# A change to a kernel

A Trainium2 kernel in raw Bass. Each change is traced through the code before it is run; then its result is given, and at the end why.

## The inputs

From the reference program:

~~~python
D_MODEL = 1024
BATCH = 1
SEQ = 1024
DEPTH = 1
DEC_BATCH = 8
DEC_SEQ = 1
PAST_LEN = 2048
PAGE_SIZE = 128
N_HEADS = 4
QK_NOPE = 128
QK_ROPE = 64
V_DIM = 128
Q_RANK = 384
KV_RANK = 256
ATTN_WIDTH = N_HEADS * V_DIM
CONV_WIDTH = D_MODEL - ATTN_WIDTH
CONV_GROUPS = 4
CONV_K = 3
D_MIX = ATTN_WIDTH + CONV_WIDTH
D_IN = Q_RANK + KV_RANK + QK_ROPE + 3 * CONV_WIDTH
PEER_HEADS = 8
PEER_KEYS = 128
PEER_EXPERTS = PEER_KEYS * PEER_KEYS
PEER_DK = 256
PEER_TOPK = 16
PEER_CHUNK = 128
Q_BLOCK = 128
ROPE_THETA = 10000.0
EPS = 1e-6
SM_SCALE = (QK_NOPE + QK_ROPE) ** -0.5
kernel_name = "hymba_mla_shortconv_peer_step"
_drawn_inputs = setup_inputs
def setup_inputs(seed: int = 0) -> dict:
    key = jax.random.key(seed)
    ks = jax.random.split(key, 32)
    n_pages = PAST_LEN // PAGE_SIZE
    in_use = DEC_BATCH * n_pages
    n_pool = in_use + max(1, in_use // 4)
    f32 = jnp.float32
    def nrm(k, shape, scale):
        return jax.random.normal(k, shape, f32) * scale
    def gain(k, shape):
        return 1.0 + 0.02 * jax.random.normal(k, shape, f32)
    page_table = jax.random.permutation(ks[5], n_pool)[:in_use].reshape(DEC_BATCH, n_pages).astype(jnp.int32)
    return {
        "x_prompt": nrm(ks[0], (BATCH, SEQ, D_MODEL), 1.0),
        "x_sample": nrm(ks[1], (DEC_BATCH, DEC_SEQ, D_MODEL), 1.0),
        "cache_ckv": nrm(ks[2], (DEPTH, n_pool, PAGE_SIZE, KV_RANK), 1.0),
        "cache_krope": nrm(ks[3], (DEPTH, n_pool, PAGE_SIZE, QK_ROPE), 1.0),
        "state_conv": nrm(ks[4], (DEPTH, DEC_BATCH, CONV_K - 1, CONV_WIDTH), 1.0),
        "page_table": page_table,
        "g_mix_norm": gain(ks[6], (DEPTH, D_MODEL)),
        "w_in": nrm(ks[7], (DEPTH, D_MODEL, D_IN), D_MODEL ** -0.5),
        "g_q": gain(ks[8], (DEPTH, Q_RANK)),
        "w_uq": nrm(ks[9], (DEPTH, Q_RANK, N_HEADS, QK_NOPE + QK_ROPE), Q_RANK ** -0.5),
        "g_kv": gain(ks[10], (DEPTH, KV_RANK)),
        "w_uk": nrm(ks[11], (DEPTH, KV_RANK, N_HEADS, QK_NOPE), KV_RANK ** -0.5),
        "w_uv": nrm(ks[12], (DEPTH, KV_RANK, N_HEADS, V_DIM), KV_RANK ** -0.5),
        "conv_w": nrm(ks[13], (DEPTH, CONV_K, CONV_WIDTH), CONV_K ** -0.5),
        "g_attn_out": gain(ks[14], (DEPTH, ATTN_WIDTH)),
        "g_conv_out": gain(ks[15], (DEPTH, CONV_WIDTH)),
        "w_o": nrm(ks[16], (DEPTH, D_MIX, D_MODEL), D_MIX ** -0.5),
        "g_ffn_norm": gain(ks[17], (DEPTH, D_MODEL)),
        "w_query": nrm(ks[18], (DEPTH, D_MODEL, PEER_HEADS * PEER_DK), D_MODEL ** -0.5),
        "sub_keys": nrm(ks[19], (DEPTH, 2, PEER_KEYS, PEER_DK // 2), (PEER_DK // 2) ** -0.5),
        "expert_u": nrm(ks[20], (DEPTH, PEER_EXPERTS, D_MODEL), D_MODEL ** -0.5),
        "expert_v": nrm(ks[21], (DEPTH, PEER_EXPERTS, D_MODEL), 0.5),
        "g_final": gain(ks[22], (D_MODEL,)),
    }
def setup_inputs(seed=0):
    import zlib
    import numpy as np
    out = dict(_drawn_inputs(seed))
    spreads = {}
    factors = {'g_q': 2.844,
     'g_attn_out': 30.939,
     'g_conv_out': 24.453,
     'g_final': 22.617,
     'g_ffn_norm': 16.142}
    for name, (base, spread) in spreads.items():
        noise = np.random.default_rng([zlib.crc32(name.encode()), seed]).standard_normal(out[name].shape)
        drawn = base * np.exp(spread * noise) if base else spread * noise
        out[name] = __import__('jax').numpy.asarray(drawn.astype(out[name].dtype))
    for name, factor in factors.items():
        out[name] = (out[name] * factor).astype(out[name].dtype)
    return out
~~~

## The kernel

This version passes the check below. Parts that the changes do not touch are left out, as marked.

~~~python
from collections import namedtuple
from contextlib import ExitStack
import concourse.bass as bass
from concourse import mybir
F32 = mybir.dt.float32
U32 = mybir.dt.uint32
I32 = mybir.dt.int32
ALU = mybir.AluOpType
ACT = mybir.ActivationFunctionType
AX = mybir.AxisListType
P = 128
D = 1024
DC = D // P
SEQ = 1024
TILES = SEQ // P
SB = 8
# ... lines 17 to 19 left out
H = 4
NOPE = 128
ROPE = 64
QR = 384
KV = 256
CW = 512
D_IN = QR + KV + ROPE + 3 * CW
PH = 8
KEYS = 128
TOPK = 16
SLOTS = PH * TOPK
EPS = 1e-6
SCALE = float(NOPE + ROPE) ** -0.5
# ... lines 33 to 43 left out
G = 4
GROUPS = SLOTS // G
RING = 2 * G
# ... lines 47 to 85 stand in the diff
        def sb(name, shape, dt=F32):
            return ctx.enter_context(nc.sbuf_tensor(name, shape, dt))
        on = namedtuple("Events", EVENTS)(*[ctx.enter_context(nc.semaphore(n)) for n in EVENTS])
# ... lines 89 to 93 left out
        F = [ctx.enter_context(nc.psum_tensor(f"front{i}", [P, 512], F32)) for i in range(6)]
        ident = sb("ident", [P, P])
        ones = sb("ones", [P, P])
        rot = sb("rot", [ROPE, ROPE])
        low_keys = sb("low_keys", [P, 512])
# ... lines 99 to 109 left out
        ckv_rows = sb("ckv_rows", [P, TILES, KV])
        ckvT = sb("ckvT", [P, 2, SEQ])
        krT = sb("krT", [ROPE, SEQ])
# ... lines 113 to 116 left out
        pick_cur = sb("pick_cur", [P, SLOTS], U32)
        pick_next = sb("pick_next", [P, SLOTS], U32)
        gate_cur = sb("gate_cur", [P, SLOTS])
        gate_next = sb("gate_next", [P, SLOTS])
        dots = sb("dots", [P, SLOTS])
        gelu = sb("gelu", [P, SLOTS])
        wgt = sb("wgt", [P, SLOTS])
# ... lines 124 to 132 left out
        q_ro = sb("q_ro", [ROPE, H, P])
# ... lines 134 to 147 left out
        picked_ab = sb("picked_ab", [P, 2, PH, TOPK])
        W = [work[:, k * D:(k + 1) * D] for k in range(5)]
        y_t = W[3]
        zb = W[0][:, 512:1024].rearrange("p (c t) -> p c t", c=4)
# ... lines 152 to 158 stand in the diff
        mix_raw, o_lat = mo[:, 0, :], mo[:, 1, :]
        cand = mo[:, :, :].rearrange("p a b -> p (a b)")
        prompt_keys = [ckv_rows[:, :, :], ckvT[:, :, :].rearrange("p c (n r) -> p (c n) r", r=KV)]
# ... lines 162 to 176 left out
        q_lat = all_rows[:, D:2 * D].rearrange("p (c h t) -> p c h t", c=2, h=H)
        q_lat_s = all_rows[:, 3 * 512:3 * 512 + 2 * H * SB].rearrange("p (c h t) -> p c h t", c=2, h=H)
        def small_col(n, w=1, rows=P):
            return small[0:rows, n:n + w]
        (C_SS, C_MS, C_Y, C_T, C_SS2, C_MS2, C_Y2, C_T2, C_SS3, C_MS3, C_Y3, C_T3, C_MAX, C_NMAX,
         C_L, C_RL) = range(16)
        C_PM, C_GM, C_PL, C_PLS, C_LIM = 16, 20, 24, 28, 32
        C_GS, C_GR = 40, 48
        def after(eng, sem, value):
            if isinstance(value, int) and value <= 0:
                return
            eng.wait_ge(sem, value)
        def waited(eng):
            eng.nop(nofuse=True)
        class Own:
            def __init__(self, eng, sem, base):
                self.eng, self.sem, self.base, self.n = eng, sem, base, 0
            def __call__(self, ins, held=False):
                self.n += 1
                ins.then_inc(self.sem, 1)
# ... lines 197 to 204 stand in the diff
            def load_x(f, T, row=0):
                after(sp, on.x1_kept, f)
                waited(sp)
                src = a["x_prompt"][0, bass.ds(row, P), :] if T == P else a["x_sample"].rearrange("b s d -> (b s) d")
# ... lines 209 to 220 left out
            def load_rope(f, T, row=0):
                after(sp, on.q_roped, f)
                waited(sp)
                sp.dma_start(cos_t[:, 0:T], a["c_rope"][0, :, bass.ds(row, T)]).then_inc(on.rope_loaded, 16)
                sp.dma_start(sin_t[:, 0:T], a["c_rope"][1, :, bass.ds(row, T)]).then_inc(on.rope_loaded, 16)
            def load_w(f, k):
                after(sp, on.w_used, f * PIECES + k - WR + 1)
# ... lines 228 to 234 stand in the diff
                    if k == 2:
                        load_rope(f, T, row)
# ... lines 237 to 247 left out
            sp.dma_start(stage_sub.rearrange("p (c n) -> p c n", c=2),
                         a["sub_keys"][0].rearrange("c k d -> k c d")).then_inc(on.sub_loaded, 16)
            sp.dma_start(low_keys[:], a["c_low"].partition_broadcast(P)).then_inc(on.gains_loaded, 16)
            sp.dma_start(g_ffn[:], a["g_ffn_norm"][0].partition_broadcast(P)).then_inc(on.gains_loaded, 16)
# ... lines 252 to 258 stand in the diff
                                     max_val=a["cache_ckv"].shape[1] - 1)
                for dst, src in what:
                    sp.dma_start(dst, a[src][0, bass.ds(page, 1)].rearrange("a k r -> k (a r)"))\
# ... lines 262 to 277 left out
            for b in range(1, SB):
                if b >= 2:
                    sp.wait_ge(on.page_pv, b - 1)
                for n in range(NPAGES):
# ... lines 282 to 288 stand in the diff
                if t == XN2_PLACE:
                    sp.wait_ge(on.u_free, TILES * SLOTS + RING)
                sp.dma_start(SPREAD[t], a["scratch"][t].partition_broadcast(P)).then_inc(on.srow_loaded, 16)
            sp.wait_ge(on.kv_stored, (TILES + 1) * 2 * 16)
# ... lines 293 to 295 left out
        def _(pe):
# ... lines 297 to 313 left out
            def proj_lat(f, T):
                xT = W[4]
                pe.wait_ge(on.xn_kept, f + 1)
                for k in range(3):
                    w = weights(f, k)
                    for m in range(2 * k, min(2 * k + 2, 5)):
                        dst = F[2][:, m * T:(m + 1) * T] if m < 3 else F[3][:, (m - 3) * T:(m - 2) * T]
# ... lines 321 to 324 left out
            def latent_norm(f, T):
# ... lines 326 to 334 left out
            def kv_rows(f, T):
# ... lines 336 to 357 left out
            def q_proj(f, T):
# ... lines 359 to 370 left out
            def q_latent(f, T):
# ... lines 372 to 382 left out
            def head_start(f, h):
# ... lines 384 to 386 left out
                    pe.wait_ge(on.q_roped, f + 1)
                    pe.wait_ge(on.kv_cols_kept, f + 1)
# ... lines 389 to 416 stand in the diff
                pe.wait_ge(on.zb_kept, f + 1)
# ... lines 418 to 423 left out
            def mix_norm(f, T):
# ... lines 425 to 429 left out
            def mix_out(f, T):
                pe.wait_ge(on.mix_normed, f + 1)
                for j in range(N_OUT):
                    w = weights(f, N_IN + j)
                    dst = F[2 + j // 2][0:T, (j % 2) * 256:(j % 2) * 256 + 256]
# ... lines 435 to 438 left out
            def ffn_turn(f, T):
# ... lines 440 to 545 left out
            def stage(f, T, name, n):
                if name == "turn":
                    turn_in(f, T)
                elif name == "latent":
                    proj_lat(f, T)
                elif name == "latent_norm":
                    latent_norm(f, T)
                elif name == "kv_rows":
                    kv_rows(f, T)
                elif name == "z_in":
                    z_group(f, T, 3, 3)
                elif name == "z_gate":
                    z_group(f, T, 5, 4)
                elif name == "conv":
                    conv_gate(f, T)
                elif name == "q_proj":
                    q_proj(f, T)
                elif name == "q_latent":
                    q_latent(f, T)
                elif name == "head":
                    if n > 0:
                        head_end(f, n - 1)
                    if n < H:
                        head_start(f, n)
                    if n > 0:
                        head_values(f, n - 1)
                elif name == "pages":
                    pages_stage(f, n)
                elif name == "attn":
                    attn_out(f, T)
                elif name == "mix_norm":
                    mix_norm(f, T)
                elif name == "mix_out":
                    mix_out(f, T)
                elif name == "ffn_turn":
                    ffn_turn(f, T)
                elif name == "query":
                    if n > 0:
                        query_end(f, T, n - 1)
# ... lines 585 to 604 stand in the diff
                for h in range(H):
                    for c in range(2):
                        last = nc.tensor.transpose(acc[:, h // 2, (h % 2) * KV + c * P:(h % 2) * KV + (c + 1) * P],
                                                   stage_uk[:, c * 512 + h * P:c * 512 + (h + 1) * P], ident[:])
                last.then_inc(on.uk_turned, 1)
            def turn_keys():
# ... lines 611 to 620 left out
                pe.wait_ge(on.uq_loaded, 16)
                pe.wait_ge(on.uv_loaded, 16)
# ... lines 623 to 629 stand in the diff
                elif name == "kv_rows":
# ... lines 631 to 637 stand in the diff
            pe.wait_ge(on.acc_free, TILES)
            for half in range(2):
                nc.tensor.matmul(acc[0:SB, half, :], ident[0:SB, 0:SB], x1_next[0:SB, half * 512:half * 512 + 512],
# ... lines 641 to 649 left out
        def _(act):
# ... lines 651 to 653 left out
            def stage(own, f, T, name, n):
# ... lines 655 to 665 left out
                elif name == "kv_rows":
                    act.wait_ge(on.kv_turned, f + 1)
# ... lines 668 to 675 stand in the diff
                        nc.scalar.copy(krT[:, bass.ds(f * P, P)], kr_t[:, 1, :]).then_inc(on.kv_cols_kept, 1)
                        ckv_out, kr_out = out["new_ckv_prompt"][0, 0, bass.ds(f * P, P)], out["new_krope_prompt"][0, 0, bass.ds(f * P, P)]
                    else:
                        nc.scalar.copy(page_s[0:1, 0:1], ones[0:1, 0:1]).then_inc(on.kv_rows_kept, 1)
# ... lines 680 to 701 left out
                elif name == "q_latent":
                    act.wait_ge(on.qlat_projected, f + 1)
                    for c in range(2):
                        last = nc.scalar.copy((q_lat if T == P else q_lat_s)[:, c, :, :], F[3 + c][:, 0:4 * T].rearrange("p (h t) -> p h t", h=H))
# ... lines 706 to 716 stand in the diff
                        nc.scalar.copy(o_lat.rearrange("p (c h t) -> p c h t", c=2, h=H)[:, :, n - 1, :],
                                       F[4][:, 0:2 * P].rearrange("p (c t) -> p c t", c=2)).then_inc(on.olat_kept, 1)
                elif name == "pages":
# ... lines 720 to 741 left out
                elif name == "query":
                    if n > 0:
                        act.wait_ge(on.key_scores_made, f * PH + n)
                        after(act, on.top_keys_done, f * PH + n - 1)
                        nc.scalar.copy(keys_s[0:T].rearrange("p c k -> p (c k)"), F[1][0:T, 0:2 * KEYS])\
                            .then_inc(on.key_scores_kept, 1)
# ... lines 748 to 756 stand in the diff
            def diag_group(it, g):
                act.wait_ge(on.w_made, it * GROUPS + g + 1)
                act.wait_ge(on.v_free, RING + it * SLOTS + (g - 1) * G)
                for s in range(g * G, (g + 1) * G):
                    nc.scalar.activation(diag[:, s % RING, :], ident2[:], ACT.Copy, scale=wgt[:, s:s + 1]).then_inc(on.diag_made, 1)
# ... lines 762 to 768 stand in the diff
                nc.scalar.activation(total, total, ACT.Square, accum_out=small_col(C_SS3, 1, T)).then_inc(on.acc_free, 1)
            def scale_start(own, it, T):
                act.wait_ge(on.y_ms, it + 1)
                rsqrt_start(own, small_col(C_Y3, 1, T), small_col(C_MS3, 1, T)).then_inc(on.y_rs, 1)
            def store(it, T):
                act.wait_ge(on.y_made, it + 1)
                dst = out["y_prompt"][0, bass.ds(it * P, P)] if T == P else out["y_sample"].rearrange("b s d -> (b s) d")
                act.dma_start(dst, y_t[0:T, :]).then_inc(on.y_stored, 16)
            def lead(it):
                gelu_group(it, 0)
# ... lines 779 to 815 stand in the diff
        @block.vector
        def _(dve):
# ... lines 818 to 844 left out
            def latents(own, f, T):
# ... lines 846 to 858 left out
                for c in range(5):
                    dst = W[1][:, c * T:(c + 1) * T] if c < 3 else ck_t[:, c - 3, 0:T]
# ... lines 861 to 871 left out
            def conv(own, f, T):
# ... lines 873 to 883 left out
            def q_rope(own, f, T):
# ... lines 885 to 892 left out
                v.tensor_tensor(q_ro[:, :, 0:T], q_ro[:, :, 0:T], t, ALU.add).then_inc(on.q_roped, 1)
            def head_start(own, f, h):
                n = f * H + h
                if h == 0:
# ... lines 897 to 916 stand in the diff
                    dve.wait_ge(on.s_new_made, 1)
# ... lines 918 to 951 left out
            def mix_norm(own, f, T):
# ... lines 953 to 962 left out
            def mix_out(own, f, T):
# ... lines 964 to 970 left out
            def ffn_norm(own, f, T):
# ... lines 972 to 991 left out
            def query(own, f, T, h):
# ... lines 993 to 997 left out
                dve.wait_ge(on.top_keys_done, f * PH + h + 1)
                grid = [T, TOPK, TOPK]
                scores = cand[0:T, h * 256:(h + 1) * 256]
                own(v.tensor_tensor(scores.rearrange("p (a b) -> p a b", a=TOPK), sv[0:T, h, 0, :].unsqueeze(2).to_broadcast(grid),
# ... lines 1002 to 1016 stand in the diff
                own(v.tensor_copy(pos_f[0:T, :, hs], pos_ab[0:T, :, hs]))
                for c in range(2):
                    own(v.tensor_tensor(hit[0:T], pos_f[0:T, c, hs].unsqueeze(3).to_broadcast(grid),
# ... lines 1020 to 1043 stand in the diff
                elif name == "turn":
                    keep_turned(f, T)
                elif name == "latent":
                    square_latents(f, T)
                elif name == "latent_norm":
                    latents(own, f, T)
                elif name == "z_gate":
                    conv_in(own, f, T)
                elif name == "conv":
                    conv(own, f, T)
                elif name == "q_latent":
                    q_rope(own, f, T)
                elif name == "head":
                    if n > 0:
                        head_end(own, f, n - 1)
                    if n < H:
                        head_start(own, f, n)
                elif name == "pages":
                    pages_stage(own, n)
                elif name == "attn":
                    square_mix(f, T)
                elif name == "mix_norm":
                    mix_norm(own, f, T)
                elif name == "mix_out":
                    mix_out(own, f, T)
                elif name == "ffn_norm":
                    ffn_norm(own, f, T)
                elif name == "ffn_turn":
                    keep_ffn_turned(f, T)
                elif name == "query":
# ... lines 1074 to 1107 stand in the diff
                mean(small_col(C_MS3, 1, T), small_col(C_SS3, 1, T), D).then_inc(on.y_ms, 1)
            def finalize(own, it, T):
                dve.wait_ge(on.y_ms, it + 1)
                dve.wait_ge(on.y_rs, it + 1)
                sharpen(own, small_col(C_MS3, 1, T), small_col(C_Y3, 1, T), small_col(C_T3, 1, T))
# ... lines 1113 to 1162 stand in the diff
                    dve.wait_ge(on.vec_kept, 1)
                elif name == "latent":
                    dve.wait_ge(on.uk_turned, 1)
# ... lines 1166 to 1168 left out
                elif name == "z_in":
                    dve.wait_ge(on.sub_turned, 1)
                    own(v.tensor_copy(sub_keysT[:].rearrange("p c k -> p (c k)"), acc[:, 0, 0:2 * KEYS]))
                    dve.wait_ge(on.state_turned, 1)
# ... lines 1173 to 1188 stand in the diff
                v.tensor_tensor_reduce(u_ring[:, t, :], u_ring[:, t, :], SPREAD[t], 1.0, 0.0, ALU.mult, ALU.add,
                                       dots[:, t:t + 1]).then_inc(on.s_dots, 1)
            dve.wait_ge(on.s_gelu, 1)
            v.tensor_tensor(s_fan[:].rearrange("p a b -> p (a b)")[:, 0:SB * SB:SB + 1], gelu[:, 0:SB], wgt[:, 0:SB], ALU.mult)\
                .then_inc(on.s_weights, 1)
            total_square(TILES, SB)
# ... lines 1195 to 1209 stand in the diff
                    else:
                        pool.wait_ge(on.v_free, it * SLOTS + s + 1)
# ... lines 1212 to 1224 stand in the diff
            pool.wait_ge(on.u_free, TILES * SLOTS + RING)
            for t in range(SB):
# ... lines 1227 to 1247 left out
    own = np.full((SB, SB), -BIG, f32)
# ... lines 1249 to 1276 left out
~~~

## The check

Each version is built for the chip and then run in the instruction-level simulator with its race detector on. The run must end, and the outputs must be finite and agree with the reference within bounds. A version can fail by a data race, a semaphore race, a deadlock, NaN or inf, wrong values, a read of memory that it has not written, or a refusal by the build. The simulator fills memory that was never written with NaN and refuses most reads of bytes that still belong to an earlier tile.

## Change 1, to the kernel above

~~~diff
--- before.py
+++ after.py
@@ -47,39 +47,50 @@
 HB = P // 2
 QUARTERS = 4
 QP = NPAGES // QUARTERS
-_FIRST = ["norm", "turn", "latent", "latent_norm", "kv_rows", "z_in", "z_gate", "conv", "q_proj", "q_latent"]
-_LAST = (["attn", "mix_norm", "mix_out", "ffn_norm", "ffn_turn"] + [("query", h) for h in range(PH // 2 + 1)] + [("select", 0)]
-         + [("query", h) for h in range(PH // 2 + 1, PH + 1)] + [("select", 1)])
-STAGES_PROMPT = _FIRST + [("head", h) for h in range(H + 1)] + _LAST
-STAGES_SAMPLE = _FIRST + [("pages", n) for n in range(SB * QUARTERS + QUARTERS)] + _LAST
-def stages_of(T):
-    return [s if isinstance(s, tuple) else (s, 0) for s in (STAGES_PROMPT if T == P else STAGES_SAMPLE)]
-def beside(g, T):
-    stages = stages_of(T)
-    span = GROUPS - 2 if T == P else GROUPS - 1
-    return [s for i, s in enumerate(stages) if i * span // len(stages) == g]
+PARTS = 4
+HP = PH // PARTS
+PG = GROUPS // PARTS
+_FIRST = ["norm", "turn", "latent", "latent_norm", "z_in", "kv_rows", "z_gate", "conv", "q_proj", "q_latent"]
+_MIX = ["attn", "mix_norm", "mix_out", "ffn_norm", "ffn_turn", ("query", 0)]
+_PARTS = [[("query", h + 1) for h in range(p * HP, (p + 1) * HP)] + [("select", p)] for p in range(PARTS)]
+def _named(stages):
+    return [s if isinstance(s, tuple) else (s, 0) for s in stages]
+FRONT = _named(_FIRST + [("head", h) for h in range(H + 1)] + _MIX + _PARTS[0])
+REST = _named(sum(_PARTS[1:], []))
+SAMPLE = _named(_FIRST + [("pages", n) for n in range(SB * QUARTERS + QUARTERS)] + _MIX) + _named(_PARTS[0]) + REST
+def plan(it):
+    if it < TILES - 1:
+        stages = ([(0, P) + s for s in REST] if it == 0 else []) + [(it + 1, P) + s for s in FRONT + REST]
+        span = GROUPS - 2
+    else:
+        stages = [(it + 1, SB) + s for s in SAMPLE]
+        span = GROUPS - 1
+    return [[s for i, s in enumerate(stages) if i * span // len(stages) == g] for g in range(GROUPS)]
+PLAN = [plan(it) for it in range(TILES)]
 LAST = TILES - 1
 def has_pages(stages):
-    return any(name == "pages" for name, n in stages)
+    return any(name == "pages" for f, T, name, n in stages)
 def block_of(s):
     return s % 2
-DVE_FRONT, DVE_PEER, ACT_FRONT, ACT_PEER = 146, 7, 5, 2
-DVE_MOVE = 4
+def long_heads(f):
+    return max(0, f - 4) * H
+def key_blocks(f, half):
+    return min(4, max(0, f + 1 - 4 * half))
 ROW_GMIX, ROW_GQ, ROW_GKV, ROW_GOUT, ROW_CONV, VEC_ROWS = 0, 8, 11, 13, 21, 33
 EVENTS = """
 value_rows_kept values_turned vec_kept uk_kept state_kept vec_loaded consts_ready uk_loaded sub_loaded
-uq_loaded uv_loaded gains_loaded pages_table_loaded vec_turned uk_turned sub_turned zeroed state_loaded
+uq_loaded uv_loaded gains_loaded pages_table_loaded vec_turned uk_turned sub_turned state_loaded
 state_turned x_loaded rope_loaded w_used in_ms in_rs x_scaled x_turned xn_kept lat_kept lat_squared lat_summed
 lat_ms lat_rs cq_normed kv_normed kr_rotated kr_roped kv_turned kv_rows_kept kv_cols_kept kv_stored zin_kept
 z_kept zb_kept conv_done q_projected q_kept qr_rotated q_roped qlat_projected qlat_kept scores_made
 scores_masked max_made exp_made probs_made probs_turned_a probs_turned_b probs_kept_a probs_kept_b pv_made
 olat_kept attn_projected attn_kept mix_squared mix_summed mix_ms mix_rs mix_normed x1_kept ffn_ms ffn_rs
 xn2_made xn2_turned xn2_kept pq_kept key_scores_made key_scores_kept top_keys_done gate_max_made gate_exp_made
-picked picked_moved picks_moved u_free v_free gelu_done w_made diag_made residual_in y_ms y_rs y_made y_stored
+picked picks_moved u_free v_free gelu_done w_made diag_made residual_in y_ms y_rs y_made y_stored
 acc_free score_rows_made score_rows_kept z_tail_turned z_tail_kept conv_stored s_new_made
 s_new_kept page_turned page_kept page_scores_made page_scores_kept page_max_made page_gmax page_gmax_spread
-page_shifted page_exp page_pv srow_stored srow_loaded s_turned s_slots s_dots s_gelu s_weights dve_front
-dve_peer act_front act_peer dve_setup dve_tail
+page_shifted page_exp page_pv srow_stored srow_loaded s_turned s_slots s_dots s_gelu s_weights dve_own
+act_own
 """.split()
 def build(nc, a, out):
     with ExitStack() as ctx:
@@ -152,7 +163,7 @@
         keys_s = W[2][:, 0:2 * KEYS].rearrange("p (c k) -> p c k", c=2)
         pos_f = W[3][:, 4 * SLOTS:6 * SLOTS].rearrange("p (c h k) -> p c h k", c=2, h=PH)
         pos_ab = W[3][:, 6 * SLOTS:8 * SLOTS].bitcast(U32).rearrange("p (c h k) -> p c h k", c=2, h=PH)
-        hit = W[0].rearrange("p (h k a) -> p h k a", h=PH // 2, k=TOPK)
+        hit = W[0][:, 0:HP * TOPK * TOPK].rearrange("p (h k a) -> p h k a", h=HP, k=TOPK)
         top_s = W[3][:, 2 * SLOTS:3 * SLOTS].rearrange("p (h k) -> p h k", h=PH)
         pos_u = W[3][:, 3 * SLOTS:4 * SLOTS].bitcast(U32).rearrange("p (h k) -> p h k", h=PH)
         x1_next, xn2_next = rows_next[:, 0, :], rows_next[:, 1, :]
@@ -197,8 +208,6 @@
                 self.eng.wait_ge(self.sem, self.base + self.n)
                 if held:
                     waited(self.eng)
-            def check(self, count):
-                assert self.n == count, (self.sem, self.n, count)
         block = ctx.enter_context(nc.Block())
         @block.sync
         def _(sp):
@@ -228,7 +237,7 @@
                 n = DC * PIECE_COLS[k]
                 sp.dma_start(w_ring[:, k % WR, 0:n], a["w_pieces"][k, :, 0:n]).then_inc(w_loaded[k % WR], 16)
             def load_tile(f, T):
-                row = sp.snap(f * P)
+                row = f * P
                 load_x(f, T, row)
                 for k in range(PIECES):
                     load_w(f, k)
@@ -252,7 +261,7 @@
             sp.dma_start(g_fin[:], a["g_final"].partition_broadcast(P)).then_inc(on.gains_loaded, 16)
             for k in range(WR, PIECES):
                 load_w(0, k)
-            with sp.Fori(1, TILES) as f:
+            for f in range(1, TILES):
                 load_tile(f, P)
             def load_page(b, n, what):
                 page = sp.value_load(page_table_sb[0:1, b * NPAGES + n:b * NPAGES + n + 1], min_val=0,
@@ -282,7 +291,7 @@
                     load_page(b, n, [(page_rows(b, n), "cache_ckv"), (pages_kr[b % 2][:, n, :], "cache_krope")])
             for k in range(N_IN + WR, PIECES):
                 load_w(TILES, k)
-            sp.wait_ge(on.picked, TILES + 1)
+            sp.wait_ge(on.picked, PARTS * (TILES + 1))
             sp.dma_start(a["scratch"], xn2_next[0:SB, :]).then_inc(on.srow_stored, 16)
             sp.wait_ge(on.srow_stored, 16)
             for t in sorted(range(SB), key=lambda t: t == XN2_PLACE):
@@ -389,28 +398,31 @@
                 else:
                     pe.wait_ge(on.scores_masked, n)
                 for half in range(2):
-                    ks = slice(half * 512, half * 512 + 512)
+                    ks = slice(half * 512, half * 512 + key_blocks(f, half) * P)
+                    if ks.stop == ks.start:
+                        continue
+                    dst = F[half][:, 0:ks.stop - ks.start]
                     for c in range(2):
-                        nc.tensor.matmul(F[half][:, :], q_lat[:, c, h, :], ckvT[:, c, ks], start=(c == 0), stop=False)
-                    last = nc.tensor.matmul(F[half][:, :], q_ro[:, h, :], krT[:, ks], start=False, stop=True)
+                        nc.tensor.matmul(dst, q_lat[:, c, h, :], ckvT[:, c, ks], start=(c == 0), stop=False)
+                    last = nc.tensor.matmul(dst, q_ro[:, h, :], krT[:, ks], start=False, stop=True)
                 last.then_inc(on.scores_made, 1)
             def head_end(f, h):
                 n = f * H + h
                 pe.wait_ge(on.probs_made, n + 1)
-                for j in range(4):
-                    last = nc.tensor.transpose(F[2][:, j * P:(j + 1) * P], W[0][:, j * P:(j + 1) * P], ident[:])
-                last.then_inc(on.probs_turned_a, 1)
-                for j in range(4):
-                    last = nc.tensor.transpose(F[3][:, j * P:(j + 1) * P], W[0][:, (4 + j) * P:(5 + j) * P], ident[:])
-                last.then_inc(on.probs_turned_b, 1)
+                for half in range(2):
+                    for j in range(key_blocks(f, half)):
+                        last = nc.tensor.transpose(F[2 + half][:, j * P:(j + 1) * P], W[0][:, (4 * half + j) * P:(4 * half + j + 1) * P], ident[:])
+                    if key_blocks(f, half):
+                        last.then_inc(on.probs_turned_b if half else on.probs_turned_a, 1)
             def head_values(f, h):
                 n = f * H + h
                 pe.wait_ge(on.probs_kept_a, n + 1)
-                pe.wait_ge(on.probs_kept_b, n + 1)
+                if key_blocks(f, 1):
+                    pe.wait_ge(on.probs_kept_b, long_heads(f) + h + 1)
                 for c in range(2):
-                    for j in range(TILES):
+                    for j in range(f + 1):
                         last = nc.tensor.matmul(F[4][:, c * P:(c + 1) * P], ckv_rows[:, j, c * P:(c + 1) * P],
-                                                W[1][:, j * P:(j + 1) * P], start=(j == 0), stop=(j == TILES - 1))
+                                                W[1][:, j * P:(j + 1) * P], start=(j == 0), stop=(j == f))
                 last.then_inc(on.pv_made, 1)
             def attn_out(f, T):
                 pe.wait_ge(on.olat_kept, (f + 1) * H if T == P else TILES * H + SB)
@@ -585,20 +597,19 @@
                     if n < PH:
                         query_start(f, T, n)
             def turn_picks():
-                pe.wait_ge(on.picked, TILES + 1)
+                pe.wait_ge(on.picked, PARTS * (TILES + 1))
                 nc.tensor.transpose(F[0][:, 0:SB], picked_ab[0:SB, 0, :, :].rearrange("p h k -> p (h k)"), ident[0:SB, 0:SB])
                 nc.tensor.transpose(F[0][:, SB:2 * SB], gate_next[0:SB, :], ident[0:SB, 0:SB]).then_inc(on.s_turned, 1)
             def tile(it, T):
-                for g in range(GROUPS):
-                    stages = beside(g, T)
+                for g, stages in enumerate(PLAN[it]):
                     before = 1 if has_pages(stages) else len(stages)
-                    for name, n in stages[:before]:
-                        stage(it + 1, T, name, n)
+                    for s in stages[:before]:
+                        stage(*s)
                     if T != P and g == GROUPS - 1:
                         turn_picks()
                     v_group(it, g)
-                    for name, n in stages[before:]:
-                        stage(it + 1, T, name, n)
+                    for s in stages[before:]:
+                        stage(*s)
             def turn_weights():
                 pe.wait_ge(on.uk_loaded, 16)
                 pe.wait_ge(on.vec_kept, 1)
@@ -623,7 +634,7 @@
             pe.wait_ge(on.consts_ready, 7 * 16)
             pe.wait_ge(on.vec_loaded, 6 * 16)
             nc.tensor.transpose(acc[:, 0, 0:VEC_ROWS], stage_vec, ident[0:VEC_ROWS, 0:VEC_ROWS]).then_inc(on.vec_turned, 1)
-            for name, n in stages_of(P):
+            for name, n in FRONT:
                 stage(0, P, name, n)
                 if name == "latent":
                     turn_weights()
@@ -631,7 +642,7 @@
                     turn_keys()
             pe.wait_ge(on.state_kept, 1)
             residual(0)
-            with pe.Fori(0, TILES - 1) as it:
+            for it in range(TILES - 1):
                 tile(it, P)
                 residual(it + 1)
             tile(TILES - 1, SB)
@@ -668,8 +679,6 @@
                     after(act, on.kv_stored, f * 2 * 16)
                     own(nc.scalar.copy(kv_rows_t[0:T, :], F[2][0:T, 0:KV + ROPE]))
                     if T == P:
-                        if isinstance(f, int):
-                            act.wait_ge(on.zeroed, 3)
                         nc.scalar.copy(ckv_rows[:, bass.ds(f, 1), :].rearrange("p a r -> p (a r)"), F[2][:, 0:KV])\
                             .then_inc(on.kv_rows_kept, 1)
                         nc.scalar.copy(ckvT[:, :, bass.ds(f * P, P)], ck_t[:, :, :])
@@ -706,11 +715,13 @@
                     last.then_inc(on.qlat_kept, 1)
                 elif name == "head":
                     if n > 0:
-                        act.wait_ge(on.probs_turned_b, f * H + n)
-                        nc.scalar.copy(W[1][:, 512:1024], F[3][:, :]).then_inc(on.probs_kept_b, 1)
+                        if key_blocks(f, 1):
+                            act.wait_ge(on.probs_turned_b, long_heads(f) + n)
+                            nc.scalar.copy(W[1][:, 512:(f + 1) * P], F[3][:, 0:key_blocks(f, 1) * P]).then_inc(on.probs_kept_b, 1)
                     if n < H:
                         act.wait_ge(on.max_made, f * H + n + 1)
-                        nc.scalar.activation(W[0], W[0], ACT.Exp, bias=small_col(C_NMAX), scale=SCALE,
+                        keys = W[0][:, 0:(f + 1) * P]
+                        nc.scalar.activation(keys, keys, ACT.Exp, bias=small_col(C_NMAX), scale=SCALE,
                                              accum_out=small_col(C_L)).then_inc(on.exp_made, 1)
                     if n > 0:
                         act.wait_ge(on.pv_made, f * H + n)
@@ -748,9 +759,10 @@
                     if n < PH:
                         act.wait_ge(on.w_used, f * PIECES + N_IN + N_OUT + n + 1)
                         nc.scalar.copy(W[3][:, 0:2 * T], F[0][:, 0:2 * T]).then_inc(on.pq_kept, 1)
-                elif name == "select" and n == 1:
-                    act.wait_ge(on.gate_max_made, f + 1)
-                    nc.scalar.activation(gate_next[0:T, :], gate_next[0:T, :], ACT.Exp).then_inc(on.gate_exp_made, 1)
+                elif name == "select":
+                    act.wait_ge(on.gate_max_made, f * PARTS + n + 1)
+                    gates = gate_next[0:T, n * HP * TOPK:(n + 1) * HP * TOPK]
+                    nc.scalar.activation(gates, gates, ACT.Exp).then_inc(on.gate_exp_made, 1)
             def gelu_group(it, g):
                 act.wait_ge(on.u_free, it * SLOTS + (g + 1) * G + RING)
                 nc.scalar.activation(gelu[:, g * G:(g + 1) * G], dots[:, g * G:(g + 1) * G], ACT.Gelu).then_inc(on.gelu_done, 1)
@@ -762,7 +774,7 @@
             def evacuate(own, it, T):
                 total = acc[0:T].rearrange("p a n -> p (a n)")
                 act.wait_ge(on.v_free, RING + ((it + 1) * SLOTS if T == P else TILES * SLOTS + 1))
-                act.wait_ge(on.picked, it + 2 if T == P else TILES + 1)
+                act.wait_ge(on.picked, PARTS * (min(it + 1, TILES) + 1))
                 act.wait_ge(on.y_stored, (it + 1) * 16)
                 waited(act)
                 own(nc.scalar.copy(y_t[0:T, :], total))
@@ -779,37 +791,30 @@
                 gelu_group(it, 1)
                 diag_group(it, 0)
             def tile(it, T):
-                own = Own(act, on.act_front, (it + 1) * ACT_FRONT)
-                for g in range(GROUPS):
+                for g, stages in enumerate(PLAN[it]):
                     if g and T == P and g + 1 < GROUPS:
                         gelu_group(it, g + 1)
                     if g:
                         diag_group(it, g)
-                    for name, n in beside(g, T):
-                        stage(own, it + 1, T, name, n)
+                    for s in stages:
+                        stage(own, *s)
                     if g and T != P and g + 1 < GROUPS:
                         gelu_group(it, g + 1)
-                if T == P:
-                    own.check(ACT_FRONT)
-                own2 = Own(act, on.act_peer, it * ACT_PEER)
-                evacuate(own2, it, P)
-                scale_start(own2, it, P)
-                own2.check(ACT_PEER)
+                evacuate(own, it, P)
+                scale_start(own, it, P)
                 if T == P:
                     lead(it + 1)
                 store(it, P)
-            own = Own(act, on.act_front, 0)
+            own = Own(act, on.act_own, 0)
             act.wait_ge(on.consts_ready, 7 * 16)
-            for name, n in stages_of(P):
+            for name, n in FRONT:
                 stage(own, 0, P, name, n)
-            own.check(ACT_FRONT)
             lead(0)
-            with act.Fori(0, TILES - 1) as it:
+            for it in range(TILES - 1):
                 tile(it, P)
             tile(TILES - 1, SB)
             act.wait_ge(on.s_dots, SB)
             nc.scalar.activation(gelu[:, 0:SB], dots[:, 0:SB], ACT.Gelu).then_inc(on.s_gelu, 1)
-            own = Own(act, on.act_peer, TILES * ACT_PEER)
             evacuate(own, TILES, SB)
             scale_start(own, TILES, SB)
             store(TILES, SB)
@@ -897,20 +902,24 @@
                     own(v.tensor_copy(small_col(C_LIM), q_limit[:, bass.ds(f, 1)]))
                     own(v.tensor_scalar(small_col(C_LIM + 1), small_col(C_LIM), -512 * BIG, None, ALU.add))
                 dve.wait_ge(on.scores_made, n + 1)
+                keys = W[0][:, 0:(f + 1) * P]
                 for half in range(2):
-                    last = v.scalar_tensor_tensor(out=W[0][:, half * 512:half * 512 + 512], in0=low_keys[:],
-                                                  scalar=small_col(C_LIM + half), in1=F[half][:, :], op0=ALU.add, op1=ALU.min)
+                    w = key_blocks(f, half) * P
+                    if w:
+                        last = v.scalar_tensor_tensor(out=W[0][:, half * 512:half * 512 + w], in0=low_keys[:, 0:w],
+                                                      scalar=small_col(C_LIM + half), in1=F[half][:, 0:w], op0=ALU.add, op1=ALU.min)
                 last.then_inc(on.scores_masked, 1)
                 dve.wait_ge(on.scores_masked, n + 1)
-                own(v.tensor_reduce(small_col(C_MAX), W[0], AX.X, ALU.max))
+                own(v.tensor_reduce(small_col(C_MAX), keys, AX.X, ALU.max))
                 v.tensor_scalar(small_col(C_NMAX), small_col(C_MAX), -SCALE, None, ALU.mult).then_inc(on.max_made, 1)
                 dve.wait_ge(on.exp_made, n + 1)
                 own(v.reciprocal(small_col(C_RL), small_col(C_L)))
-                v.tensor_scalar(W[0], W[0], small_col(C_RL), None, ALU.mult).then_inc(on.probs_made, 1)
+                v.tensor_scalar(keys, keys, small_col(C_RL), None, ALU.mult).then_inc(on.probs_made, 1)
             def head_end(own, f, h):
                 n = f * H + h
+                w = key_blocks(f, 0) * P
                 dve.wait_ge(on.probs_turned_a, n + 1)
-                v.tensor_copy(W[1][:, 0:512], F[2][:, :]).then_inc(on.probs_kept_a, 1)
+                v.tensor_copy(W[1][:, 0:w], F[2][:, 0:w]).then_inc(on.probs_kept_a, 1)
             def pages_stage(own, n):
                 b, q = divmod(n, QUARTERS)
                 if n == 0:
@@ -1002,15 +1011,15 @@
                                     sv[0:T, h, 1, :].unsqueeze(1).to_broadcast(grid), ALU.add), held=True)
                 own(top16(own, top_s[0:T, h, :], scores, pos_u[0:T, h, :]))
             def spread_blocks(dst, src, first, end):
-                pairs = dst[:, :].rearrange("p (q j) -> p q j", j=2)
+                to = dst[:, :].rearrange("p (q j) -> p q j", j=2)
+                by = src[:, :].rearrange("p (q i) -> p q i", i=2)
                 for i in range(2):
                     for j in range(2):
-                        last = v.tensor_copy(pairs[i * HB:(i + 1) * HB, first:end, j],
-                                             src[j * HB:(j + 1) * HB, i * HB + first:i * HB + end])
+                        last = v.tensor_copy(to[i * HB:(i + 1) * HB, first:end, j], by[j * HB:(j + 1) * HB, first:end, i])
                 return last
-            def look_up(own, T, half):
-                hs = slice(half * PH // 2, (half + 1) * PH // 2)
-                grid = [T, PH // 2, TOPK, TOPK]
+            def look_up(own, T, part):
+                hs = slice(part * HP, (part + 1) * HP)
+                grid = [T, HP, TOPK, TOPK]
                 own(v.tensor_copy(si[0:T, hs], si_u[0:T, hs]))
                 own(v.tensor_scalar(pos_ab[0:T, 0, hs], pos_u[0:T, hs], 4, None, ALU.logical_shift_right))
                 own(v.tensor_scalar(pos_ab[0:T, 1, hs], pos_u[0:T, hs], TOPK - 1, None, ALU.bitwise_and))
@@ -1020,24 +1029,30 @@
                                         iota16[0:T].unsqueeze(1).unsqueeze(1).to_broadcast(grid), ALU.is_equal))
                     own(v.tensor_tensor(hit[0:T], hit[0:T], si[0:T, hs, c].unsqueeze(2).to_broadcast(grid), ALU.mult))
                     own(v.tensor_reduce(picked_ab[0:T, c, hs], hit[0:T], AX.X, ALU.add))
-            def select(own, f, T):
-                gates = gate_next[0:T, :].rearrange("p (h k) -> p h k", h=PH)
-                v.tensor_tensor(gates, top_s[0:T], top_s[0:T, :, 0:1].to_broadcast([T, PH, TOPK]), ALU.subtract)\
+            def move_gates(part):
+                return spread_blocks(gate_cur, gate_next, part * HB // PARTS, (part + 1) * HB // PARTS)
+            def move_picks(f, part):
+                after(dve, on.v_free, RING + (f - 1) * SLOTS + (part + 1) * SLOTS // PARTS if f else 0)
+                spread_blocks(pick_cur, pick_next, part * HB // PARTS, (part + 1) * HB // PARTS).then_inc(on.picks_moved, 1)
+            def select(own, f, T, part):
+                hs = slice(part * HP, (part + 1) * HP)
+                gates = gate_next[0:T, :].rearrange("p (h k) -> p h k", h=PH)[:, hs]
+                v.tensor_tensor(gates, top_s[0:T, hs], top_s[0:T, hs, 0:1].to_broadcast([T, HP, TOPK]), ALU.subtract)\
                     .then_inc(on.gate_max_made, 1)
-                look_up(own, T, 1)
-                dve.wait_ge(on.gate_exp_made, f + 1)
-                total = small_col(C_GS, PH, T)
+                look_up(own, T, part)
+                dve.wait_ge(on.gate_exp_made, f * PARTS + part + 1)
+                total = small_col(C_GS, HP, T)
                 own(v.tensor_reduce(total, gates, AX.X, ALU.add))
-                own(v.reciprocal(small_col(C_GR, PH, T), total))
-                own(v.tensor_tensor(gates, gates, small_col(C_GR, PH, T).unsqueeze(2).to_broadcast([T, PH, TOPK]), ALU.mult))
-                dst = pick_next[0:T, :].rearrange("p (h k) -> p h k", h=PH) if T == P else picked_ab[0:T, 0]
-                v.scalar_tensor_tensor(out=dst, in0=picked_ab[0:T, 0], scalar=float(KEYS), in1=picked_ab[0:T, 1],
+                own(v.reciprocal(small_col(C_GR, HP, T), total))
+                own(v.tensor_tensor(gates, gates, small_col(C_GR, HP, T).unsqueeze(2).to_broadcast([T, HP, TOPK]), ALU.mult))
+                dst = (pick_next[0:T, :].rearrange("p (h k) -> p h k", h=PH) if T == P else picked_ab[0:T, 0])[:, hs]
+                v.scalar_tensor_tensor(out=dst, in0=picked_ab[0:T, 0, hs], scalar=float(KEYS), in1=picked_ab[0:T, 1, hs],
                                        op0=ALU.mult, op1=ALU.add).then_inc(on.picked, 1)
-                dve.wait_ge(on.picked, f + 1)
-                if T == P:
-                    if not isinstance(f, int):
-                        dve.wait_ge(on.v_free, f * SLOTS - SLOTS // 2 + RING)
-                    spread_blocks(pick_cur, pick_next, 0, HB // 2).then_inc(on.picked_moved, 1)
+                dve.wait_ge(on.picked, f * PARTS + part + 1)
+                if T == P and (f == 0 or part < PARTS - 1):
+                    assert f == 0 or weighed[0] >= (f - 1) * GROUPS + (part + 1) * PG
+                    own(move_gates(part))
+                    move_picks(f, part)
             def stage(own, f, T, name, n):
                 if name == "norm":
                     norm_in(own, f, T)
@@ -1074,34 +1089,27 @@
                     if n > 0:
                         query(own, f, T, n - 1)
                 elif name == "select":
-                    if n == 0:
-                        look_up(own, T, 0)
-                    else:
-                        select(own, f, T)
+                    select(own, f, T, n)
             def dot_group(it, g, first=0, end=G):
                 for r in range(first, end):
                     slot = (g % 2) * G + r
                     dve.wait_ge(u_loaded[slot], (it * (GROUPS // 2) + g // 2 + 1) * 16)
                     v.tensor_tensor_reduce(u_ring[:, slot, :], u_ring[:, slot, :], xn2_cur[:, block_of(r), :], 1.0, 0.0, ALU.mult, ALU.add,
                                            dots[:, g * G + r:g * G + r + 1]).then_inc(on.u_free, 1)
+            weighed = [0]
             def weigh_group(it, g):
                 dve.wait_ge(on.gelu_done, it * GROUPS + g + 1)
                 s = slice(g * G, (g + 1) * G)
                 v.tensor_tensor(wgt[:, s], gelu[:, s], gate_cur[:, s], ALU.mult).then_inc(on.w_made, 1)
+                weighed[0] = it * GROUPS + g + 1
             def move_on(own, f):
-                if not isinstance(f, int):
-                    dve.wait_ge(on.w_made, f * GROUPS)
-                    dve.wait_ge(on.u_free, f * SLOTS + RING)
-                own(spread_blocks(gate_cur, gate_next, 0, HB))
+                if f:
+                    own(move_gates(PARTS - 1))
                 for i in range(2):
                     for j in range(2):
                         last = v.tensor_copy(xn2_cur[i * HB:(i + 1) * HB, j, :], xn2_next[j * HB:(j + 1) * HB, :])
                         if i or j:
                             own(last)
-            def move_picks(f):
-                if not isinstance(f, int):
-                    dve.wait_ge(on.v_free, f * SLOTS + RING)
-                spread_blocks(pick_cur, pick_next, HB // 2, HB).then_inc(on.picks_moved, 1)
             def total_square(it, T):
                 dve.wait_ge(on.acc_free, it + 1)
                 waited(dve)
@@ -1113,50 +1121,43 @@
                 v.scalar_tensor_tensor(out=y_t[0:T, :], in0=y_t[0:T, :], scalar=small_col(C_Y3, 1, T), in1=g_fin[0:T, :],
                                        op0=ALU.mult, op1=ALU.mult).then_inc(on.y_made, 1)
             def tile(it, T):
-                own = Own(dve, on.dve_front, (it + 1) * DVE_FRONT)
-                for g in range(GROUPS):
-                    stages = beside(g, T)
+                for g, stages in enumerate(PLAN[it]):
                     half = G // 2 if has_pages(stages) else G
                     if g and g + 1 < GROUPS:
                         dot_group(it, g + 1, 0, half)
                     if g:
                         weigh_group(it, g)
                     before = 1 if has_pages(stages) else len(stages)
-                    for name, n in stages[:before]:
-                        stage(own, it + 1, T, name, n)
+                    for s in stages[:before]:
+                        stage(own, *s)
                     if g and g + 1 < GROUPS:
                         dot_group(it, g + 1, half, G)
-                    for name, n in stages[before:]:
-                        stage(own, it + 1, T, name, n)
+                    for s in stages[before:]:
+                        stage(own, *s)
                 if T == P:
-                    own.check(DVE_FRONT)
-                own2 = Own(dve, on.dve_peer, it * DVE_PEER + DVE_MOVE)
-                if T == P:
-                    move_on(own2, it + 1)
+                    move_on(own, it + 1)
                     dot_group(it + 1, 0)
                     total_square(it, P)
                     dot_group(it + 1, 1)
                     weigh_group(it + 1, 0)
-                    finalize(own2, it, P)
-                    move_picks(it + 1)
-                    own2.check(DVE_PEER)
+                    finalize(own, it, P)
+                    move_picks(it + 1, PARTS - 1)
                 else:
                     dve.wait_ge(on.s_turned, 1)
                     v.tensor_copy(s_pick[:], F[0][:, 0:SB]).then_inc(on.s_slots, 1)
-                    own2(v.tensor_copy(wgt[:, 0:SB], F[0][:, SB:2 * SB]))
+                    own(v.tensor_copy(wgt[:, 0:SB], F[0][:, SB:2 * SB]))
                     total_square(it, P)
-                    finalize(own2, it, P)
-            own = Own(dve, on.dve_setup, 0)
+                    finalize(own, it, P)
+            own = Own(dve, on.dve_own, 0)
             own(v.memset(z_ext[:, :, 0:2], 0.0))
             v.memset(s_fan[:], 0.0).then_inc(on.u_free, RING)
             v.memset(gelu[:], 0.0).then_inc(on.v_free, RING)
             v.memset(dots[:], 0.0).then_inc(on.y_stored, 16)
             dve.wait_ge(on.consts_ready, 7 * 16)
-            front = Own(dve, on.dve_front, 0)
-            for name, n in stages_of(P):
+            for name, n in FRONT:
                 if name == "head" and n == 0:
                     dve.wait_ge(on.gains_loaded, 3 * 16)
-                stage(front, 0, P, name, n)
+                stage(own, 0, P, name, n)
                 if name == "norm":
                     dve.wait_ge(on.vec_turned, 1)
                     v.tensor_copy(vec_cols[:], acc[:, 0, 0:VEC_ROWS]).then_inc(on.vec_kept, 1)
@@ -1173,16 +1174,13 @@
                     for k in range(2):
                         last = v.tensor_copy(z_s[:, :, k, :], acc[:, 1, 0:8 * SB].rearrange("p (c b k) -> p c b k", c=4, k=2)[:, :, :, k])
                     last.then_inc(on.state_kept, 1)
-            front.check(DVE_FRONT)
-            move_on(Own(dve, on.dve_peer, 0), 0)
-            move_picks(0)
+            move_on(own, 0)
             dot_group(0, 0)
             dot_group(0, 1)
             weigh_group(0, 0)
-            with dve.Fori(0, TILES - 1) as it:
+            for it in range(TILES - 1):
                 tile(it, P)
             tile(TILES - 1, SB)
-            own = Own(dve, on.dve_tail, 0)
             dve.wait_ge(on.srow_loaded, SB * 16)
             for t in range(SB):
                 dve.wait_ge(u_loaded[t], (TILES * (GROUPS // 2) + 1) * 16)
@@ -1195,15 +1193,12 @@
             finalize(own, TILES, SB)
         @block.gpsimd
         def _(pool):
-            pool.memset(ckv_rows[:], 0.0).then_inc(on.zeroed, 1)
-            pool.memset(ckvT[:], 0.0).then_inc(on.zeroed, 1)
-            pool.memset(krT[:], 0.0).then_inc(on.zeroed, 1)
             def gather(table, ring, slot, loaded, pick):
                 pool.indirect_dma_start(ring[:, slot, :], None, a[table][0],
                                         bass.IndirectOffsetOnAxis(ap=pick, axis=0)).then_inc(loaded[slot], 16)
             def gather_group(it, g, table, ring, loaded):
-                if g * G == SLOTS // 2:
-                    pool.wait_ge(on.picks_moved, it + 1)
+                if g % PG == 0:
+                    pool.wait_ge(on.picks_moved, it * PARTS + g // PG + 1)
                 for s in range(g * G, (g + 1) * G):
                     if table == "expert_u":
                         pool.wait_ge(on.u_free, it * SLOTS + s + 1)
@@ -1212,13 +1207,12 @@
                     waited(pool)
                     gather(table, ring, s % RING, loaded, pick_cur[:, s:s + 1])
             def tile(it):
-                pool.wait_ge(on.picked_moved, it + 1)
                 gather_group(it, 0, "expert_u", u_ring, u_loaded)
                 for g in range(GROUPS):
                     if g + 1 < GROUPS:
                         gather_group(it, g + 1, "expert_u", u_ring, u_loaded)
                     gather_group(it, g, "expert_v", v_ring, v_loaded)
-            with pool.Fori(0, LAST) as it:
+            for it in range(LAST):
                 tile(it)
             tile(LAST)
             pool.wait_ge(on.s_slots, 1)
~~~

### Trace

1. The diff, in order.
- Constants and plan: PARTS=4, HP=2, PG=8. z_in now precedes kv_rows. Select becomes four parts. `plan(it)` gives stages with explicit f. f=0's REST moves into tile 0. `long_heads` and `key_blocks` appear. Semaphores `zeroed`, `picked_moved` and the Own family are replaced or dropped.
- `hit` shrinks to 2 heads (512 columns of W[0]).
- `check` goes. SP uses Python loops and waits `PARTS * (TILES + 1)` on `picked`.
- PE head_start, head_end, head_values: F[0]..F[4], W[0], W[1], `probs_turned_b`, `probs_kept_b` limited to f+1 key blocks.
- PE tile and setup walk PLAN and FRONT.
- ACT: `zeroed` wait dropped; head copies and Exp narrowed; select per part; evacuate waits on `picked` by parts; one Own.
- DVE: keys narrowed; spread_blocks mapping; select, move_gates, move_picks; tile; setup.
- Pool: memsets of ckv_rows, ckvT, krT dropped; `picks_moved` waited once per 8 groups.

2. Spread mapping. Does the new column pairing still cover every pick once? Target partition block i, column 2q+j takes source block j, column 2q+i. Slot s=2q+j uses `xn2_cur[:, block_of(s)]`, which holds token half j on both partition halves. Each token of half j gets columns 2q and 2q+1 from i=0,1. Part p takes q from 16p to 16p+15, columns 32p to 32p+31, exactly the two heads of that part. Both gates and picks use the same function. The mapping closes.

3. Plan for tile 0. REST has 9 stages and FRONT has 10+5+6+3=24, so 42 in total, span 30. f=0's select 1, 2, 3 have indices 2, 5, 8 and land at g=1, 3, 5. Pool needs `picks_moved` 2 at u group 8, 3 at group 16, 4 at group 24. DVE gives them at g=1, 3, 5, when it needs only u groups up to 6. No cycle. `weigh_group(0, 8)` comes at g=8, after `move_gates(1)` at g=1.

4. Later tiles. For it=1, FRONT+REST is 33 stages. Select 0 is index 23, g=20; select 1 index 26, g=23; select 2 index 29, g=26; select 3 index 32, g=29. The assert for part 0, f=2 needs weighed >= 32+8; at g=20 it is 32+21=53. Part 1 needs 48, has 56. Part 2 needs 56, has 59. For it=0, f=1: selects at indices 32, 35, 38 give g=22, 25, 27; needs are 8, 16, 24 and have 23, 26, 28. Part 3 moves in `move_on` after all 32 groups. `move_picks(f, part)` waits `RING + (f-1)*128 + 32*(part+1)` on `v_free`, the count at which the old tile's columns of that part have been consumed; with part 3 that is the whole tile. At f=1, part 2 that is 8+96=104, 24 groups, and PE has no need of a later DVE result to reach it. This closes.

5. Removed zero fill. Who writes each key block before its read? At f, PE reads `ckvT[:, c, ks]` up to (f+1)*128 columns, `krT` the same, and `ckv_rows[:, j]` for j<=f. ACT has written blocks 0..f, and `pe.wait_ge(on.kv_cols_kept, f + 1)` is printed. At f=0: 128 columns of F[0] are written, DVE reads `F[0][:, 0:128]`, Exp covers `W[0][:, 0:128]`, transposition covers j=0, and `W[1][:, 0:128]` is read. At f=4, half 1 has one block: `W[1][:, 512:640]`, fed from `F[3][:, 0:128]`. No unwritten byte is read on this path.

6. Counts of the b semaphores. For f=4, h=0: PE increments `probs_turned_b` to 1, ACT waits `0 + 1`, PE waits `probs_kept_b` 1. For f=5, h=0 all are 5. At f=7, h=3, long_heads is 12 and the wait is 16. Consistent. Waits in left-out lines cannot be checked.

7. What did the b wait order besides W[1]? For f<4 PE no longer waits for `probs_kept_b`, so the other accesses that wait covered are traced.
PE in stage n issues head_end(n-1), head_start(n), head_values(n-1). ACT in stage n issues the b copy for n-1, Exp for n, then `act.wait_ge(on.pv_made, f * H + n)` and the copy of `F[4][:, 0:2 * P]` to o_lat, which increments `olat_kept`.
Before the change, head_values(n) waited on a b copy that ACT makes in stage n+1, behind the o_lat copy of stage n. That closed the reuse of F[4].

8. The same reuse at f=0, heads 0 and 1. PE head_values(0) writes F[4] and sets `pv_made`=1. ACT stage 1: Exp for head 1 sets `exp_made`=2, then it waits `pv_made` 1 and reads F[4]. PE stage 2: head_end(1) waits `probs_made` 2; head_start(2) waits `scores_masked` 2; head_values(1) waits `probs_kept_a` 2 and, since `key_blocks(0, 1)` is 0, nothing more. It then issues `matmul(F[4][:, c * P...], start=(j == 0))`.

9. Does any of those waits imply the ACT read is finished? `probs_kept_a` 2 comes from DVE after `probs_turned_a` 2, from PE after `probs_made` 2, from DVE after `exp_made` 2. That Exp stands in front of the F[4] copy in ACT's queue, so its completion says nothing of the copy. `scores_masked` 2 comes from DVE before it even waits for `exp_made` 2. The first ACT event behind the copy is `exp_made` 3, and DVE needs it only for `probs_made` 3, which PE waits for in stage 3, after head_values(1). The printed `olat_kept` wait is in attn_out, after all heads. head_end and head_values are printed whole, and head_start(2) waits only for `scores_masked` 2, so no hidden wait stands between.

10. The two accesses touch the same bank, all partitions and the same 256 columns: ACT reads while TensorE may write. The Trainium skill's PSUM page says two engines on one bank and quadrant at once raise a collision, and that the chip does not arbitrate. In time the copy usually finishes first, as PE has transposes and DVE work ahead, but no semaphore says so. The pair recurs for heads 1 to 3 at f=0..3, and is absent from f=4.

11. Other places. z_in now runs on PE before kv_rows, and the setup hook on DVE after z_in waits `sub_turned`, which PE gives after kv_rows. PE's kv_rows follows DVE's latent_norm, already issued, so no cycle is visible. Whether z_group waits for F[3]'s latent readers is in left-out lines. evacuate waits `picked` 8 at it=0, covering top_s in W[3] for f=1, and 36 for the last two. W[0] is safe: DVE's next write follows `scores_made`, incremented by PE behind all the transposes.

12. Weighing. The picks, gates, key limits and counts close. The missing order on F[4] between ACT's o_lat copy and the next head's value matmuls is present on every schedule from the first tile on, and a race detector that follows semaphores would be expected to report it. It would be met in the set-up FRONT, ahead of anything the tile loop could bring. The forecast is a data race on PSUM.

Verdict before the run: it fails with a data race (chance of passing: 8 in 100).

### Result

The version failed with a data race.

~~~text
PsumBankConflict: PSUM bank conflict (core 0): PE WRITE(front4) and the earlier Activation READ(front4) both use PSUM bank 6, partitions 0-31, and nothing orders them: the earlier instruction is Activation instruction #22 and engine PE is only synchronized with Activation instructions through #21.
Prior Instruction I-12998 : ACT TensorCopy wait:S[pv_made]>=1 out=[dt.float32@mo_set+1024:[[2048, 128], [512, 2], [1, 128]]] in=[dt.float32@front4_set:[[512, 128], [1, 256]]]  update:S[olat_kept]++1
Current Instruction I-3375 :  PE Matmult wait:S[probs_kept_a]>=2 out=[dt.float32@front4_set:[[512, 128], [1, 128]]] in=[dt.float32@work_set+1024:[[5120, 128], [1, 128]], dt.float32@ckv_rows_set:[[2048, 128], [1, 128]]] start_tensor_calc=True stop_tensor_calc=True tile_size=(128, 128) tile_position=(0, 0) 
~~~

## Trying a fix

Steps 7 to 10 found this fault. `front4` is `F[4]`, bank 6. The Activation read waits for `pv_made` >= 1 and bumps `olat_kept`; the PE write waits only for `probs_kept_a` >= 2. `head_values` must wait until `olat_kept` counts the previous head's copy. Placed there, the wait covers every head and tile.

~~~diff
--- before.py
+++ after.py
@@ -418,4 +418,5 @@
                 n = f * H + h
                 pe.wait_ge(on.probs_kept_a, n + 1)
+                after(pe, on.olat_kept, n)
                 if key_blocks(f, 1):
                     pe.wait_ge(on.probs_kept_b, long_heads(f) + h + 1)
~~~

The n-th `olat_kept` increment follows the previous head's copy out of `F[4]`; that copy waits for `pv_made` n and stands in ACT's queue behind the Exp of this head, and PE has already issued the work that both rest on, so the wait closes the race without a cycle. At n = 0 `after` emits nothing, and across tiles attn_out has already waited for the same count. The remaining risk is a second fault in the tile loop, where selects, gate moves and left-out page code now run in parts; the printed counts close. Chance of passing: 76 in 100.

The patched version failed with a data race.

~~~text
RaceCondition: Single-core race (core 0)
WRITE(gate_cur) without proper synchronization with prior op READ(gate_cur) which is DVE instruction #891, but this WRITE is only synchronized with DVE instructions through #890.
Prior Instruction I-17883 : DVE TensorTensor wait:S[gelu_done]>=31 out=[dt.float32@wgt_set+120:[[128, 128], [1, 4]]] in=[dt.float32@gelu_set+120:[[128, 128], [1, 4]], dt.float32@gate_cur_set+120:[[128, 128], [1, 4]]] op=AluOpType.mult  update:S[w_made]++1
Current Instruction I-17886 : DVE TensorCopy out=[dt.float32@gate_cur_set+96:[[128, 64], [2, 16]]] in=[dt.float32@gate_next_set+96:[[128, 64], [2, 16]]] 
~~~

### A second try, on top of the first

The run shows the first cause was right: the `front4` conflict is gone, and a second fault that it hid now shows. I-17883 waits for `gelu_done` >= 31, so it is `weigh_group(0, 30)`, which reads `gate_cur` columns 120 to 123. I-17886 is the first copy of `move_gates(PARTS - 1)` in `move_on(own, 1)`, writing even columns from 96, 120 among them. Groups 30 and 31 carry no stage, as the span is 30, so no later wait on `own` covers the read, DVE #891. The change deleted `dve.wait_ge(on.w_made, f * GROUPS)`, which did. It has to return inside `if f:`, before the copies. The moves in `select` need nothing: their part's weighings precede the waits on `own` and `picked` there. The `xn2_cur` copies follow the wait of `own(move_gates(...))`.

~~~diff
--- before.py
+++ after.py
@@ -1106,4 +1106,5 @@
             def move_on(own, f):
                 if f:
+                    dve.wait_ge(on.w_made, f * GROUPS)
                     own(move_gates(PARTS - 1))
                 for i in range(2):
~~~

When `move_on` for f runs, DVE has issued exactly f * 32 increments of `w_made`: each earlier tile weighs all its groups, and group 0 of the next comes after the move. The wait can therefore be met, and it covers groups 30 and 31. It brings no new dependency on another engine. What remains is a fault later in the loop or in the left-out page code, which this run had not reached; the printed orders there look closed. Chance of passing: 77 in 100.

The patched version passed the check.

Both edits cure their faults: neither reported pair returns, and the run ends with outputs in bounds; the patched version was not run on a chip. The wait on `w_made` restores an order on DVE that the change removed. Apart from that deleted wait, nothing of the change is given up, and the printed moves in `select` need no further mending.

## Why change 1 failed

In the passing kernel the unconditional `pe.wait_ge(on.probs_kept_b, n + 1)` protected `F[4]`, because ACT made the copy that raises `probs_kept_b` one stage later, behind the earlier `o_lat` copy. The Trainium skill's PSUM page gives the rule: TensorE writing and ScalarE reading one bank and quadrant at once collide, and hardware does not arbitrate. A chip would be exposed whenever the accesses overlap, or the copy comes late and reads the next head's sums; how often is not run.

For `gate_cur` the rule is the race detector's: a later write on DVE needs a completion wait or an explicit drain that covers DVE's earlier read. Issue order alone did not satisfy it. The printed run does not show that a chip would give wrong values for this read followed by a write on one engine.

The trace in hindsight. Step 9 decided the first fault, on steps 7 and 8; these steps hold.

The second fault lies under step 4. "Part 3 moves in `move_on` after all 32 groups" gives the order of issue, and the trace never asks which wait shows that the last weighings are complete. The build-time count `weighed` cannot show it either, and its assert guards the moves in `select`, not the one in `move_on`. Step 1 lists the rewritten moves without naming the removed waits on `w_made` and `u_free`, so step 12's "gates" closed in count only.

The patched version restores the first of those waits. The second was not needed for the check: the `xn2_cur` copies come after the wait inside `own(move_gates(PARTS - 1))`, which stands behind the dot groups in DVE's queue. Step 11 leaves the readers of `F[3]` to left-out lines; the passing run reported nothing there.

To carry over. When a wait is removed or made conditional, list every earlier instruction that it also covered, same-engine reads included, and check that another wait or an explicit drain still orders what those instructions read or wrote before the next conflicting access to the same buffer or PSUM bank; a count of issued instructions is no proof that they completed.
